# A change to a kernel

A Trainium2 kernel in raw Bass. Each change is traced through the code before it is run; then its result is given, and at the end why.

## The inputs

From the reference program:

~~~python
D_MODEL = 1024
BATCH = 1
SEQ = 512
DEPTH = 1
DEC_BATCH = 8
DEC_SEQ = 16
PAST_LEN = 1024
CHUNK = 64
CONV_W = 4
LRU_WIDTH = 1024
LRU_HEADS = 8
LRU_BLOCK = LRU_WIDTH // LRU_HEADS
LRU_C = 8.0
D_INNER = 2 * D_MODEL
SSD_HEAD_DIM = 64
SSD_HEADS = D_INNER // SSD_HEAD_DIM
SSD_GROUPS = 4
HEADS_PER_GROUP = SSD_HEADS // SSD_GROUPS
D_STATE = 128
SSD_CONV_DIM = D_INNER + 2 * SSD_GROUPS * D_STATE
N_BRANCH = 2
FFN_DIM = 2816
EPS = 1e-6
IN_COLS = 2 * LRU_WIDTH + D_INNER + SSD_CONV_DIM + SSD_HEADS + N_BRANCH * D_MODEL
kernel_name = 'hybrid_rglru_ssd_macaron_stream_step'
~~~

The reference program's inputs, by name, type and shape:

~~~text
x_prompt: float32 [1, 512, 1024]
x_sample: float32 [8, 16, 1024]
state_lru_conv: float32 [1, 8, 3, 1024]
state_lru_h: float32 [1, 8, 1024]
state_ssd_conv: float32 [1, 8, 3, 3072]
state_ssd_h: float32 [1, 8, 32, 64, 128]
norm_ffn1_g: float32 [1, 1024]
ffn1_w_up: float32 [1, 1024, 5632]
ffn1_w_down: float32 [1, 2816, 1024]
norm_mix_g: float32 [1, 1024]
w_in: float32 [1, 1024, 9248]
b_gate: float32 [1, 2048]
lru_conv_w: float32 [1, 4, 1024]
lru_conv_b: float32 [1, 1024]
lru_w_rg: float32 [1, 8, 128, 128]
lru_b_rg: float32 [1, 1024]
lru_w_ig: float32 [1, 8, 128, 128]
lru_b_ig: float32 [1, 1024]
lru_lambda: float32 [1, 1024]
ssd_conv_w: float32 [1, 4, 3072]
ssd_conv_b: float32 [1, 3072]
ssd_dt_bias: float32 [1, 32]
ssd_A_log: float32 [1, 32]
ssd_D: float32 [1, 32]
ssd_norm_g: float32 [1, 2048]
w_br_lru: float32 [1, 1024, 1024]
w_br_ssd: float32 [1, 2048, 1024]
w_out: float32 [1, 1024, 1024]
norm_ffn2_g: float32 [1, 1024]
ffn2_w_up: float32 [1, 1024, 5632]
ffn2_w_down: float32 [1, 2816, 1024]
norm_final_g: float32 [1024]
~~~

## The kernel

This version passes the check below. Parts that the changes do not touch are left out, as marked.

~~~python
from contextlib import ExitStack
import concourse.bass as bass
from concourse import mybir
F32 = mybir.dt.float32
F32R = mybir.dt.float32r
ACT = mybir.ActivationFunctionType
ALU = mybir.AluOpType
P = 128
D_MODEL = 1024
SEQ, DEC_B, DEC_L = 512, 8, 16
TOK = SEQ + DEC_B * DEC_L
HALF = TOK // 2
KT = D_MODEL // P
NT = TOK // P
# ... lines 15 to 17 left out
GROUPS, HPG = 4, 8
PAIRS = HPG // 2
D_INNER = 2048
CONV_TILES = KT + 24
COL_GATE, COL_Z, COL_XBC, COL_DT, COL_MIX = 1024, 2048, 4096, 7168, 7200
HIST = 3
EXT_P = HIST + SEQ
EXT = EXT_P + DEC_B * (HIST + DEC_L)
TAIL = HIST * (1 + DEC_B)
# ... lines 27 to 29 left out
UP_UNITS = [2 * n for n in FFN_GROUPS]
FFN_UNITS = sum(UP_UNITS) + 8 * len(FFN_GROUPS)
PRE_OUTS = 2 + 2 * NT
# ... lines 33 to 42 stand in the diff
U_END, O_FIN = U_FFN2 + FFN_UNITS, O_FFN2 + FFN_UNITS
V_SCW, V_SCB, V_LCB = 0, 96, 120
V_LCW, V_BR, V_BI, V_LAM, V_NF1, V_NMIX, V_NF2, V_SNG, V_BG = (128 + x for x in (0, 32, 40, 48, 56, 64, 72, 80, 96))
V_SET1 = 112
def norm_index(kind):
    return {"ffn1": 0, "mix": 1, "grp": 2, "ffn2": 2 + GROUPS}[kind]
SQ_FFN1, SQ_MIX, SQ_GRP, SQ_FFN2 = 0, KT, 2 * KT, 2 * KT + GROUPS * PAIRS
# ... lines 50 to 58 left out
SP, SP_GRP = 7, 4 * 7 + 6
DT_V, DT_A = 16, 8
N_PARAMS, N_CONST = 17, 18
SEMAPHORES = """const xin0 xin1 xin2 xin3 xin4 params w_in0 w_in1 w_hi_done w_lo_done out_ready out_free
# ... lines 63 to 69 stand in the diff
def halves(ap):
    return ap.rearrange("p (h c) -> p h c", h=2)
def sampled(ap):
    return ap.rearrange("p (b c) -> p b c", b=DEC_B)
def layer(nc, x_prompt, x_sample, state_lru_conv, state_lru_h, state_ssd_conv, state_ssd_h,
# ... lines 75 to 77 left out
          w_br_lru, w_br_ssd, w_out, norm_ffn2_g, ffn2_w_up, ffn2_w_down, norm_final_g,
# ... lines 79 to 81 left out
    with ctx:
        def sb(stack, name, shape, dt=F32):
            return stack.enter_context(nc.sbuf_tensor(name, shape, dt))
        s = {n: ctx.enter_context(nc.semaphore(n)) for n in SEMAPHORES}
        resid = sb(ctx, "resid", [P, KT, TOK])
        act_hi = sb(ctx, "act_hi", [P, KT, TOK], F32R)
        act_lo = sb(ctx, "act_lo", [P, KT, TOK], F32R)
# ... lines 89 to 108 left out
        rtmp = sb(ctx, "rtmp", [P, TOK])
# ... lines 110 to 116 left out
        with ExitStack() as sc:
            h_hi = sb(sc, "h_hi", [P, 8, TOK], F32R)
            h_lo = sb(sc, "h_lo", [P, 8, TOK], F32R)
            ff_t = sb(sc, "ff_t", [P, TOK])
            ff_a = sb(sc, "ff_a", [P, TOK])
            ff_h = sb(sc, "ff_h", [P, TOK])
            tail_rows = sb(sc, "tail_rows", [TAIL, CONV_TILES * P])
            htail_rows = sb(sc, "htail_rows", [1 + DEC_B, D_MODEL])
            g_fin = sb(sc, "g_fin", [P, D_MODEL])
            y_out = sb(sc, "y_out", [P, 2, D_MODEL])
            fin = sb(sc, "fin", [P, 8, NT])
        y_sq = squares[:, :, 0:512]
        mix = ExitStack()
        acc_ssd = sb(mix, "acc_ssd", [P, KT, TOK])
# ... lines 131 to 137 stand in the diff
        with ExitStack() as sc:
            w_gates = sb(sc, "w_gates", [P, 2, P])
            xc, t_r, t_i, l_a, l_t2, l_a2, l_u, g_2, g_q, g_t, h_seq = (
                sb(sc, n, [P, TOK]) for n in
# ... lines 142 to 156 left out
        xf = sb(mix, "xf", [P, PAIRS + 2, TOK])
        sz = sb(mix, "sz", [P, PAIRS, TOK])
# ... lines 159 to 173 left out
        with ExitStack() as sc:
            yn_hi = sb(sc, "yn_hi", [P, PAIRS, TOK], F32R)
            yn_lo = sb(sc, "yn_lo", [P, PAIRS, TOK], F32R)
        mix.close()
        pu = [ctx.enter_context(nc.psum_tensor(f"pu{i}", [P, 2, 512], F32)) for i in range(2)]
# ... lines 179 to 184 stand in the diff
            return pu[o % 2][:, :, 0:HALF]
        FFNS = ((U_FFN1, O_FFN1, 0, ffn1_w_up[0], ffn1_w_down[0]),
                (U_FFN2, O_FFN2, 22, ffn2_w_up[0], ffn2_w_down[0]))
        W_IN = w_in[0]
# ... lines 189 to 191 left out
        def ffn_plan(u, o, ci):
            for gi, n in enumerate(FFN_GROUPS):
# ... lines 194 to 197 left out
        def _(sp):
            def load(k, base, per, i, src, nk=KT, wide=False):
                side = (base + k) % 2
                if not (isinstance(i, int) and base + per * i + k < 2):
                    sp.wait_ge(s["w_lo_done"], per * i + (base + k - 1))
                dst = w_raw[:, side, 0:nk, :]
                if wide:
                    dst = w_raw[:, side, :, :].rearrange("p (k two) c -> p k (two c)", two=2)
                sp.dma_start(dst, src).then_inc(s[f"w_in{side}"], 16)
            def cols(w, c, k0=0, nk=KT, width=P):
                return w[k0 * P:(k0 + nk) * P, bass.ds(c, width)].rearrange("(k p) c -> p k c", p=P)
            def load_ffn(u, o, ci, w_up, w_down, first):
                tile0 = 0
                for gi, n, uu, _, _, ud, _ in ffn_plan(u, o, ci):
# ... lines 212 to 219 left out
                    with sp.Fori(0, KT // 2) as i:
                        for k in range(2):
                            load(k, ud, 2, i, cols(w_down, i * (2 * P) + k * P, tile0, n), n)
                    tile0 += n
            for t in range(NT):
                src = x_prompt[0, t * P:(t + 1) * P, :] if t < NT - 1 else x_sample.rearrange("b l d -> (b l) d")
                sp.dma_start(x_rows[:, t, :], src).then_inc(s[f"xin{t}"], 16)
            load_ffn(*FFNS[0], True)
            with sp.Fori(0, KT) as j:
                for k in range(2):
                    load(k, U_LRU, 2, j, cols(W_IN, j * P + k * COL_GATE))
            load(0, U_DT, 1, 0, cols(W_IN, COL_DT))
            with sp.Fori(0, GROUPS) as g:
                for k in range(PAIRS):
                    load(k, U_GRP, GRP_UNITS, g, cols(W_IN, g * 512 + (COL_XBC + k * P)))
# ... lines 235 to 249 stand in the diff
            load_ffn(*FFNS[1], False)
            for t in range(NT):
                sp.wait_ge(s["out_free"], O_FIN + t + 1)
                dst = y_prompt[0, t * P:(t + 1) * P, :] if t < NT - 1 else y_sample.rearrange("b l d -> (b l) d")
                sp.dma_start(dst, y_out[:, t % 2, :]).then_inc(s["y_dma"], 16)
                if t < NT - 1:
                    sp.wait_ge(s["y_dma"], 16 * (t + 1))
            sp.wait_ge(s["y_dma"], 16 * NT)
        @block.gpsimd
        def _(pool):
# ... lines 260 to 287 left out
            pool.wait_ge(s["out_free"], O_LRU)
            pool.dma_start(x_spill, resid[:, :, :].rearrange("p k t -> p (k t)")).then_inc(s["spill"], 16)
            pool.memset(ext[:, 0:HIST], 0.0).then_inc(s["hist_in"], 1)
            pool.memset(acc_ssd[:, 0, :], 0.0).then_inc(s["htail_in"], 1)
            pool.memset(acc_ssd[:, 1:KT, :], 0.0).then_inc(s["acc_zero"], 1)
            def history(n, c):
                pool.wait_ge(s["conv"], n * 7 + 1)
                dst = ext[:, EXT_P:EXT].rearrange("p (b c) -> p b c", b=DEC_B)[:, :, 0:HIST]
                src = hist[:, bass.ds(c, 1), :].rearrange("p o (b w) -> p (o b) w", b=DEC_B)
                pool.tensor_copy(dst, src).then_inc(s["hist_in"], 1)
            def last_rows(n, c):
                pool.wait_ge(s["ext_in"], n * 3 + 3)
                dst = tail[:, bass.ds(c, 1), :].rearrange("p o w -> p (o w)")
                pool.tensor_copy(dst[:, 0:HIST], ext[:, SEQ:EXT_P]).then_inc(s["tail_in"], 1)
                src = ext[:, EXT_P:EXT].rearrange("p (b c) -> p b c", b=DEC_B)[:, :, DEC_L:DEC_L + HIST]
                pool.tensor_copy(dst[:, HIST:TAIL].rearrange("p (b w) -> p b w", b=DEC_B), src).then_inc(s["tail_in"], 1)
                pool.wait_ge(s["tail_in"], n * 2 + 2)
            with pool.Fori(0, KT) as j:
                pool.wait_ge(s["gates_mm"], j + 1)
                pool.dma_start(w_gates[:, 0, :], lru_w_rg[0, bass.ds(j, 1)].rearrange("o i j -> i (o j)")).then_inc(s["wg_in"], 16)
                pool.dma_start(w_gates[:, 1, :], lru_w_ig[0, bass.ds(j, 1)].rearrange("o i j -> i (o j)")).then_inc(s["wg_in"], 16)
# ... lines 309 to 313 left out
                pool.tensor_copy(dst[:, 1:1 + DEC_B], h_seq[:, SEQ + DEC_L - 1:TOK:DEC_L]).then_inc(s["htail_in"], 1)
# ... lines 315 to 318 left out
            with pool.Fori(0, GROUPS) as g:
                pool.wait_ge(s["out_free"], g * GRP_OUTS + O_GRP)
                pool.dma_start(e_g[:, :], e_spill[bass.ds(g * HPG, HPG), :]).then_inc(s["eg_in"], 16)
                with nc.allow_non_contiguous_dma(reason="one number per head"):
                    pool.dma_start(d_g[:, :], ssd_D[0, bass.ds(g * HPG, HPG)].rearrange("(h o) -> h o", o=1)).then_inc(s["eg_in"], 16)
                pool.memset(ht[:, :, :], 0.0).then_inc(s["ht_zero"], 1)
                def load_state(qq):
                    for a in range(2):
                        pool.dma_start(h0[:, a, :, :], h_src[bass.ds(g * PAIRS + (2 * qq + a), 1)].rearrange(
                            "o r b n -> r (o b) n")).then_inc(s["h0_in"], 16)
# ... lines 329 to 334 left out
                for t in range(NT):
# ... lines 336 to 338 left out
                    for part, dst in ((da_hr, m_hi), (da_lo, m_lo)):
                        col = part[:, t, bass.ds(g * HPG, HPG)]
                        if part is da_hr:
                            col = col.bitcast(F32)
                        pool.tensor_tensor(dst[:, :, :], col.unsqueeze(2).to_broadcast([P, HPG, P]), le,
# ... lines 344 to 347 left out
                                   ALU.mult).then_inc(s["bseq"], 1)
                pool.wait_ge(s["hs_out"], g * 64 + 32)
# ... lines 350 to 355 stand in the diff
            pool.dma_start(lru_conv_p[0, 0], tail_rows[0:HIST, 0:D_MODEL]).then_inc(s["tails_out"], 16)
            pool.dma_start(ssd_conv_p[0, 0], tail_rows[0:HIST, D_MODEL:]).then_inc(s["tails_out"], 16)
            pool.dma_start(lru_conv_s[0].rearrange("b w c -> (b w) c"), tail_rows[HIST:TAIL, 0:D_MODEL]).then_inc(s["tails_out"], 16)
            pool.dma_start(ssd_conv_s[0].rearrange("b w c -> (b w) c"), tail_rows[HIST:TAIL, D_MODEL:]).then_inc(s["tails_out"], 16)
            pool.dma_start(lru_h_p[0], htail_rows[0:1, :]).then_inc(s["tails_out"], 16)
            pool.dma_start(lru_h_s[0], htail_rows[1:1 + DEC_B, :]).then_inc(s["tails_out"], 16)
            pool.dma_start(g_fin[:, :], norm_final_g.rearrange("(o d) -> o d", o=1).to_broadcast([P, D_MODEL])).then_inc(s["gfin"], 16)
# ... lines 363 to 365 left out
        def _(pe):
            def open_out(o):
                if not (isinstance(o, int) and o < 2):
                    pe.wait_ge(s["out_free"], o - 1)
            def products(dst, side, tiles, hi, lo, ready=None):
                n, at, ins = 3 * len(tiles), 0, None
                for k, c in tiles:
                    if ready:
                        ready(k)
                    for w, a in ((w_hi, hi), (w_hi, lo), (w_lo, hi)):
                        for h in range(2):
                            ins = pe.matmul(dst[:, h, :], w[:, side, c, :], a[:, k, h * HALF:(h + 1) * HALF],
                                            start=(at == 0), stop=(at == n - 1))
                        at += 1
                ins.then_inc(s["out_ready"], 1)
            def unit(ub, ob, per_u, per_o, i, hi, lo, nk=KT, ready=None):
                pe.wait_ge(s["w_lo_done"], i * per_u + (ub + 1))
                open_out(i * per_o + ob)
                products(out(ob), ub % 2, [(t, t) for t in range(nk)], hi, lo, ready)
# ... lines 385 to 392 left out
            def ffn(u, o, ci, sq0):
                norm_sum(sq0, KT)
                def cut(k):
                    pe.wait_ge(s["xl_done"], sq0 + (k + 1))
                for gi, n, uu, ou, cc, ud, od in ffn_plan(u, o, ci):
                    with pe.Fori(0, n) as i:
                        for k in range(2):
                            unit(uu + k, ou + k, 2, 2, i, act_hi, act_lo,
                                 ready=cut if gi == 0 and k == 0 else None)
# ... lines 402 to 431 left out
            with pe.Fori(0, KT) as j:
                for k in range(2):
                    unit(U_LRU + k, O_LRU + k, 2, 2, j, act_hi, act_lo,
                         ready=(lambda t: pe.wait_ge(s["xl_done"], SQ_MIX + t + 1)) if k == 0 else None)
# ... lines 436 to 457 left out
            with pe.Fori(0, GROUPS) as g:
                def grp_unit(k, nk=KT):
                    unit(U_GRP + k, O_GRP + k, GRP_UNITS, GRP_OUTS, g, act_hi, act_lo)
                def sv(t, step):
                    pe.wait_ge(s["ssd_v"], g * SV_GRP + (SV * t + step))
                def scores(t):
                    tile = slice(t * P, (t + 1) * P)
                    if t == 0:
                        pe.wait_ge(s["xb_out"], g * 6 + 6)
# ... lines 467 to 479 left out
                    else:
                        pe.wait_ge(s["hp_cp"], g + 1)
# ... lines 482 to 487 left out
                def inner(t):
# ... lines 489 to 493 left out
                    ins.then_inc(s["ssd_p"], 1)
                    for q in range(PAIRS):
# ... lines 496 to 501 stand in the diff
                for q in range(PAIRS):
                    c = q * (DEC_B + 1)
                    pe.matmul(pn[1][:, 0, c:c + DEC_B], sel[:, q, :], e_g[:, SEQ + DEC_L - 1:TOK:DEC_L],
                              start=True, stop=True)
# ... lines 506 to 514 stand in the diff
                    for q in range(PAIRS):
                        ins = pe.matmul(pn[0][:, 1, q * P:(q + 1) * P],
                                        ht[:, 2 * q:2 * q + 2, :].rearrange("n a b -> n (a b)"),
                                        xf[:, PAIRS + 1, t * P:(t + 1) * P], start=True, stop=True)
# ... lines 519 to 525 left out
                ins.then_inc(s["hp_mm"], 1)
                scores(NT - 1)
                inner(NT - 1)
                pe.wait_ge(s["bseq"], g + 1)
# ... lines 530 to 543 stand in the diff
                                            xf[:, PAIRS + 1, c:c + DEC_L], start=True, stop=True)
# ... lines 545 to 551 stand in the diff
                            ins = pe.matmul(pu[o % 2][:, b, :], xdd[:, 2 * q:2 * q + 2, :].rearrange("p h d -> p (h d)"),
# ... lines 553 to 572 stand in the diff
                         ready=(lambda t: pe.wait_ge(s["ml_done"], t + 1)) if k == 0 else None)
            for a in range(4):
                o = O_TAIL + a
# ... lines 576 to 585 left out
            pe.wait_ge(s["out_free"], O_FIN)
# ... lines 587 to 593 left out
        def _(act):
            def cut_weights(u, per, i):
                side = u % 2
                act.wait_ge(s[f"w_in{side}"], i * (8 * per) + 16 * (u // 2 + 1))
                act.activation(w_hi[:, side, :, :], w_raw[:, side, :, :], ACT.Copy).then_inc(s["w_hi_done"], 1)
            def take(u, o, per_u, per_o, i, ahead=True):
                act.wait_ge(s["out_ready"], i * per_o + (o + 1))
                if ahead:
                    cut_weights(u + 2, per_u, i)
            def norm(n, sq0, src, count, scale, ready):
                for k in range(count):
                    ready(k)
                    if k >= 2:
                        act.wait_ge(s["sq_summed"], sq0 + (k - 1))
                    act.activation(squares[:, k % 2, :], src[:, k, :], ACT.Square).then_inc(s["sq_done"], 1)
                act.wait_ge(s["sq_summed"], sq0 + count)
                act.activation(halves(rtmp[:, :]), pn[0][:, :, 0:HALF], ACT.Ln, scale=scale,
                               bias=eps_col[:, 0:1]).then_inc(s["rs_act"], 1)
                act.wait_ge(s["rs_act"], n * 2 + 1)
                act.activation(rstd[:, :], rtmp[:, :], ACT.Exp, scale=-0.5).then_inc(s["rs_act"], 1)
# ... lines 614 to 617 left out
            def ffn(u, o, ci, n_norm, sq0, final):
                norm(n_norm, sq0, resid, KT, 1.0 / D_MODEL, lambda k: act.wait_ge(s["out_free"], o))
                norm_cut(sq0, KT, act_hi)
                for gi, n, uu, ou, cc, ud, od in ffn_plan(u, o, ci):
                    with act.Fori(0, n) as i:
                        take(uu, ou, 2, 2, i)
                        act.activation(halves(ff_t[:, :]), out(ou), ACT.Tanh, scale=0.5).then_inc(s["ff_th"], 1)
                        take(uu + 1, ou + 1, 2, 2, i)
                        act.wait_ge(s["out_free"], i * 2 + (ou + 2))
                        act.activation(feature_tile(h_hi, i), ff_h[:, :], ACT.Copy).then_inc(s["ff_hi"], 1)
# ... lines 628 to 638 left out
            for src, t, r in rows:
                act.dma_start(vec_rows[r:r + src.shape[0], t, :], src).then_inc(s["params"], 16)
            act.dma_start(hist_rows[:, 0:D_MODEL], state_lru_conv[0].rearrange("b w c -> (b w) c")).then_inc(s["params"], 16)
            act.dma_start(hist_rows[:, D_MODEL:], state_ssd_conv[0].rearrange("b w c -> (b w) c")).then_inc(s["params"], 16)
# ... lines 643 to 654 left out
            act.activation(lam_t[:, 1, :], lam_t[:, 0, :], ACT.Exp, scale=-1.0).then_inc(s["start_a"], 1)
# ... lines 656 to 658 left out
            norm(1, SQ_MIX, resid, KT, 1.0 / D_MODEL, lambda k: act.wait_ge(s["out_free"], O_LRU))
            norm_cut(SQ_MIX, KT, act_hi)
            def to_ext(o, per_o, i, n):
                act.wait_ge(s["hist_in"], n + 2)
                act.activation(ext[:, HIST:HIST + HALF], pu[o % 2][:, 0, 0:HALF], ACT.Copy).then_inc(s["ext_in"], 1)
                act.activation(ext[:, HIST + HALF:EXT_P], pu[o % 2][:, 1, 0:SEQ - HALF], ACT.Copy).then_inc(s["ext_in"], 1)
                act.activation(ext[:, EXT_P:EXT].rearrange("p (b c) -> p b c", b=DEC_B)[:, :, HIST:],
                               sampled(pu[o % 2][:, 1, SEQ - HALF:HALF]), ACT.Copy).then_inc(s["ext_in"], 1)
            with act.Fori(0, KT) as j:
# ... lines 668 to 674 left out
                act.activation(halves(g_2[:, :]), out(O_LRU + 1), ACT.Square).then_inc(s["lru_a"], 1)
                act.wait_ge(s["gates_mm"], j + 2)
                act.activation(halves(t_r[:, :]), pn[0][:, :, 0:HALF], ACT.Tanh, scale=0.5,
                               bias=v(j + V_BR)).then_inc(s["lru_a"], 1)
                act.activation(halves(t_i[:, :]), pn[1][:, :, 0:HALF], ACT.Tanh, scale=0.5,
                               bias=v(j + V_BI)).then_inc(s["lru_a"], 1)
                lv(LV_Q)
                act.activation(g_t[:, :], g_q[:, :], ACT.Tanh, scale=GELU_C).then_inc(s["lru_a"], 1)
                lv(LV_LA)
                act.activation(l_a[:, :], t_r[:, :], ACT.Exp).then_inc(s["lru_a"], 1)
                act.activation(l_t2[:, :], t_r[:, :], ACT.Tanh).then_inc(s["lru_a"], 1)
# ... lines 686 to 688 left out
                act.activation(l_u[:, :], l_t2[:, :], ACT.Sqrt, scale=-1.0).then_inc(s["lru_a"], 1)
            take(U_DT, O_DT, 1, 1, 0)
            act.wait_ge(s["out_free"], O_DT + 1)
            act.activation(dt_e[:, :], dt_x[:, :], ACT.Abs).then_inc(s["dt_a"], 1)
            act.wait_ge(s["dt_a"], 1)
            act.activation(dt_e[:, :], dt_e[:, :], ACT.Exp, scale=-1.0).then_inc(s["dt_a"], 1)
# ... lines 695 to 699 left out
            act.wait_ge(s["dt_v"], 14)
            act.activation(da_hr[:, :, :], da_col[:, :, :], ACT.Copy).then_inc(s["dt_a"], 1)
            act.wait_ge(s["dt_p"], 2)
# ... lines 703 to 752 stand in the diff
                    take(U_OUT + k, O_OUT + k, 2, 2, i)
            ffn(U_FFN2, O_FFN2, 22, 2 + GROUPS, SQ_FFN2, True)
# ... lines 755 to 763 left out
        def _(dve):
            def stt(dst, a, scalar, b, op0, op1):
                return dve.scalar_tensor_tensor(out=dst, in0=a, scalar=scalar, in1=b, op0=op0, op1=op1)
            def cut_weights(u, per, i):
                side = u % 2
                dve.wait_ge(s["w_hi_done"], i * per + (u + 1))
                dve.tensor_tensor(w_lo[:, side, :, :], w_raw[:, side, :, :], w_hi[:, side, :, :].bitcast(F32),
                                  ALU.subtract).then_inc(s["w_lo_done"], 1)
            def take(u, o, per_u, per_o, i, ahead=True):
                if ahead:
                    cut_weights(u + 2, per_u, i)
                dve.wait_ge(s["out_ready"], i * per_o + (o + 1))
            def norm(n, sq0, src, count, scale, gain, hi, lo):
                dve.wait_ge(s["rs_act"], n * 2 + 2)
                var, r, t = rvar[:, :], rstd[:, :], rtmp[:, :]
                steps = [lambda: dve.tensor_scalar(halves(var), pn[0][:, :, 0:HALF], scale, EPS, ALU.mult, ALU.add),
                         lambda: dve.tensor_tensor(t, var, r, ALU.mult),
                         lambda: dve.tensor_tensor(t, t, r, ALU.mult),
                         lambda: dve.tensor_scalar(t, t, -0.5, 1.5, ALU.mult, ALU.add),
                         lambda: dve.tensor_tensor(r, r, t, ALU.mult)]
                for j, step in enumerate(steps):
                    step().then_inc(s["rs_step"], 1)
                    dve.wait_ge(s["rs_step"], n * 5 + (j + 1))
                def rest(k):
                    dve.wait_ge(s["xh_done"], sq0 + (k + 1))
                    dve.tensor_tensor(lo[:, k, :], squares[:, k % 2, :], hi[:, k, :].bitcast(F32),
                                      ALU.subtract).then_inc(s["xl_done"], 1)
                for k in range(count):
                    if k >= 2:
                        rest(k - 2)
                        dve.wait_ge(s["xl_done"], sq0 + (k - 1))
                    stt(squares[:, k % 2, :], src[:, k, :], v(gain(k)), r, ALU.mult, ALU.mult).then_inc(s["xn_done"], 1)
                for k in range(count - 2, count):
                    rest(k)
            def ffn(u, o, ci, n_norm, sq0, gain, final):
                norm(n_norm, sq0, resid, KT, 1.0 / D_MODEL, lambda k: gain + k, act_hi, act_lo)
                for gi, n, uu, ou, cc, ud, od in ffn_plan(u, o, ci):
                    with dve.Fori(0, n) as i:
                        take(uu, ou, 2, 2, i)
                        dve.wait_ge(s["ff_th"], i + (cc + 1))
                        stt(halves(ff_a[:, :]), halves(ff_t[:, :]), 1.0, out(ou), ALU.add, ALU.mult).then_inc(s["out_free"], 1)
                        take(uu + 1, ou + 1, 2, 2, i)
                        dve.wait_ge(s["out_free"], i * 2 + (ou + 1))
                        dve.tensor_tensor(halves(ff_h[:, :]), halves(ff_a[:, :]), out(ou + 1), ALU.mult).then_inc(s["out_free"], 1)
# ... lines 808 to 834 left out
            dve.tensor_copy(hist[:, :, :].rearrange("p (b c) w -> p b (c w)", b=2), pu[0][:, :, 0:384]).then_inc(s["out_free"], 1)
            dve.wait_ge(s["out_ready"], 2 * NT + 2)
            chained("start_v", 0, dve.tensor_copy(vec[:, :], pu[1][:, 0, 0:240]), 1)
            dve.tensor_copy(h0_lru[:, :, :].rearrange("p k b -> p (k b)"), pu[1][:, 1, 0:KT * DEC_B]).then_inc(s["out_free"], 1)
# ... lines 839 to 855 left out
            def convolve(dst, n, per_o, i, o, w, step, bias):
                dve.wait_ge(s["ext_in"], n * 3 + 3)
                es_ = ext[:, EXT_P:EXT].rearrange("p (b c) -> p b c", b=DEC_B)
                dp, ds = dst[:, 0:SEQ], sampled(dst[:, SEQ:TOK])
                dve.tensor_scalar(dp, ext[:, 0:SEQ], v(w), v(bias), ALU.mult, ALU.add).then_inc(s["out_free"], 1)
# ... lines 861 to 869 left out
            with dve.Fori(0, KT) as j:
# ... lines 871 to 887 left out
                stt(halves(g_t[:, :]), halves(g_t[:, :]), 1.0, out(O_LRU + 1), ALU.add, ALU.mult).then_inc(s["out_free"], 1)
# ... lines 889 to 901 left out
                dve.wait_ge(s["out_free"], j * 2 + (O_LRU + 2))
                done(stt(feature_tile(resid, j), g_t[:, :], 0.5, h_seq[:, :], ALU.mult, ALU.mult))
            take(U_DT, O_DT, 1, 1, 0)
            dve.tensor_scalar(halves(dt_x[:, :]), out(O_DT)[0:HEADS], head_vec[:, 0:1], None, ALU.add).then_inc(s["out_free"], 1)
# ... lines 906 to 925 left out
            with dve.Fori(0, GROUPS) as g:
# ... lines 927 to 931 left out
                    dve.wait_ge(s["ssd_a"], g * (SA * NT) + (SA * t + step))
                def sv(t, step):
# ... lines 934 to 939 stand in the diff
                    convolve(xf[:, k, :], g * 6 + (KT + k), GRP_OUTS, g, O_GRP + k, c + V_SCW, 24, c + V_SCB)
                    dve.wait_ge(s["xb_th"], g * 6 + (k + 1))
# ... lines 942 to 947 stand in the diff
                    sa(t, SA_BT)
                    done(dve.tensor_tensor(cbm[:, :], pn[0][:, 1, P:2 * P], le_mask[:, t // (NT - 1), :], ALU.mult))
                    x_tok = pn[0][:, 0, :].rearrange("p (h d) -> p h d", h=HPG)
                    done(dve.tensor_tensor(xd[:, :, :], x_tok, per_head(dt_col[:, t, bass.ds(g * HPG, HPG)]), ALU.mult))
                    done(dve.tensor_tensor(xdd[:, :, :], x_tok, per_head(dd_col[:, t, bass.ds(g * HPG, HPG)]), ALU.mult))
# ... lines 953 to 967 stand in the diff
                            for a in range(2):
                                q = 2 * qq + a
                                dec = eq[:, q * (DEC_B + 1):q * (DEC_B + 1) + DEC_B]
# ... lines 971 to 981 stand in the diff
                    done(dve.tensor_tensor(yv, pn[0][:, 1, :], es, ALU.mult))
                    sv(t, SV_T1)
                    done(dve.tensor_tensor(yv, yv, pn[0][:, 0, :], ALU.add))
                    sv(t, SV_T2)
                    for q in range(PAIRS):
                        c = q * (DEC_B + 1) + DEC_B
                        ins = stt(xf[:, q, tile], xf[:, q, tile], eq[:, c:c + 1], y_t[:, q, :], ALU.mult, ALU.add)
                    done(ins)
                    if t < NT - 1:
                        done(dve.tensor_tensor(ht[:, :, :], ht[:, :, :], per_head(e_tot[:, t, bass.ds(g * HPG, HPG)]), ALU.mult))
# ... lines 992 to 994 left out
                        done(dve.tensor_tensor(hv, hv, pn[1][:, 1, :], ALU.add))
                    if t == NT - 2:
                        dve.wait_ge(s["hp_mm"], g + 1)
                        dve.tensor_copy(hp_rows[:, :, :].rearrange("p q n -> p (q n)"), pn[1][:, 1, :]).then_inc(s["hp_cp"], 1)
# ... lines 999 to 1032 stand in the diff
                dve.tensor_tensor(act_lo[:, k, :], resid[:, k, :], act_hi[:, k, :].bitcast(F32), ALU.subtract).then_inc(s["ml_done"], 1)
            dve.wait_ge(s["reload"], 16)
            dve.wait_ge(s["ml_done"], KT)
            with dve.Fori(0, KT // 2) as i:
                for k in range(2):
                    take(U_OUT + k, O_OUT + k, 2, 2, i)
                    stt(halves(feature_tile(resid, i * 2 + k)), out(O_OUT + k), 0.5,
                        halves(feature_tile(x_res, i * 2 + k)), ALU.mult, ALU.add).then_inc(s["out_free"], 1)
            for a in range(5):
                o = O_TAIL + a
                dve.wait_ge(s["out_ready"], o + 1)
                dst, rows_ = (tail_rows[:, a * D_MODEL:(a + 1) * D_MODEL], TAIL) if a < 4 else (htail_rows[:, :], 1 + DEC_B)
                dve.tensor_copy(dst.rearrange("p (b c) -> p b c", b=2), pu[o % 2][0:rows_, :, :]).then_inc(s["out_free"], 1)
            ffn(U_FFN2, O_FFN2, 22, 2 + GROUPS, SQ_FFN2, V_NF2, True)
            dve.wait_ge(s["gfin"], 16)
            for t in range(NT):
# ... lines 1049 to 1059 left out
                stt(y_out[:, t % 2, :].rearrange("p (b c) -> p b c", b=2), pu[(O_FIN + t) % 2][:, :, :], f[5],
                    g_fin[:, :].rearrange("p (b c) -> p b c", b=2), ALU.mult, ALU.mult).then_inc(s["out_free"], 1)
# ... lines 1062 to 1085 left out
~~~

## The check

Each version is built for the chip and then run in the instruction-level simulator with its race detector on. The run must end, and the outputs must be finite and agree with the reference within bounds. A version can fail by a data race, a semaphore race, a deadlock, NaN or inf, wrong values, a read of memory that it has not written, or a refusal by the build. The simulator fills memory that was never written with NaN and refuses most reads of bytes that still belong to an earlier tile.

## Change 1, to the kernel above

~~~diff
--- before.py
+++ after.py
@@ -33,10 +33,15 @@
 U_FFN1, O_FFN1 = 0, PRE_OUTS
 U_LRU, O_LRU = U_FFN1 + FFN_UNITS, O_FFN1 + FFN_UNITS
 U_DT, O_DT = U_LRU + 2 * KT, O_LRU + 2 * KT
-GRP_UNITS, GRP_OUTS = 14, 26
+GRP_UNITS, GRP_OUTS = 18, 30
+UG_Z, UG_MIX, UG_BR = 6, 10, 14
+OG_Z = 6
+OG_MIX = (10, 15, 20, 21)
+OG_OLD, OG_NEW = (11, 16), (13, 18)
+OG_BR = 22
 U_GRP, O_GRP = U_DT + 1, O_DT + 1
 U_MRG, O_MRG = U_GRP + GROUPS * GRP_UNITS, O_GRP + GROUPS * GRP_OUTS
-U_OUT, O_OUT = U_MRG + 3 * KT, O_MRG + 3 * KT
+U_OUT, O_OUT = U_MRG + KT, O_MRG + KT
 O_TAIL = O_OUT + KT
 TAIL_OUTS = 5
 U_FFN2, O_FFN2 = U_OUT + KT, O_TAIL + TAIL_OUTS
@@ -63,7 +68,7 @@
 sq_done sq_summed rs_act rs_step xn_done xh_done xl_done ff_th ff_hi ff_lo start_v start_a
 hist_in ext_in conv tail_in wg_in gates_mm lru_v lru_a htail_in spill e_out eg_in
 dt_v dt_a dt_p gtr xb_th xb_out z_th z_out eq_mm eq_cp m_built ht_zero ssd_p ssd_a ssd_v bseq
-h0_in hs_step hs_out hp_mm hp_cp hp_out yz acc_zero mg_a mg_v yl_hi_done yl_lo_done
+h0_in hs_step hs_out hp_mm hp_cp hp_out yz acc_zero gate_th gate_out gate_in mg_b mg_v yl_hi_done yl_lo_done
 mh_done ml_done reload tails_out gfin fin_a fin_v y_dma""".split()
 def feature_tile(buf, i):
     return buf[:, bass.ds(i, 1), :].rearrange("p o n -> p (o n)")
@@ -131,7 +136,8 @@
         with ExitStack() as mrg:
             yl_hi = sb(mrg, "yl_hi", [P, KT, TOK], F32R)
             yl_lo = sb(mrg, "yl_lo", [P, KT, TOK], F32R)
-            m_t, m_a, m_b = (sb(mrg, n, [P, TOK]) for n in ("m_t", "m_a", "m_b"))
+            gates = sb(mrg, "gates", [P, 2, 2 * TOK])
+            m_a, m_b = (sb(mrg, n, [P, TOK]) for n in ("m_a", "m_b"))
         with ExitStack() as ob:
             x_res = sb(ob, "x_res", [P, KT, TOK])
         ext = sb(mix, "ext", [P, EXT])
@@ -179,6 +185,8 @@
         pn = [ctx.enter_context(nc.psum_tensor(f"pn{i}", [P, 2, 512], F32)) for i in range(2)]
         x_spill = nc.dram_tensor("x_spill", [P, KT * TOK], F32, kind="Internal").ap()
         e_spill = nc.dram_tensor("e_spill", [HEADS, TOK], F32, kind="Internal").ap()
+        gate_spill = nc.dram_tensor("gate_spill", [KT, P, 2 * TOK], F32, kind="Internal").ap()
+        gate_buf = (rtmp[:, :], ext[:, HIST:HIST + TOK], ext[:, HIST:HIST + TOK], rtmp[:, :])
         def v(col, n=1):
             return vec[:, bass.ds(col, n)]
         def out(o):
@@ -235,15 +243,21 @@
                 for k in range(2):
                     load(4 + k, U_GRP, GRP_UNITS, g, cols(W_IN, g * P + (COL_XBC + D_INNER + k * 512)))
                 for k in range(PAIRS):
-                    load(6 + k, U_GRP, GRP_UNITS, g, cols(W_IN, g * 512 + (COL_Z + k * P)))
+                    load(UG_Z + k, U_GRP, GRP_UNITS, g, cols(W_IN, g * 512 + (COL_Z + k * P)))
+                for f in range(4):
+                    m, kind = divmod(f, 2)
+                    load(UG_MIX + f, U_GRP, GRP_UNITS, g, cols(W_IN, g * 256 + (COL_MIX + kind * D_MODEL + m * P)))
                 for r in range(4):
                     src = w_br_ssd[0][bass.ds(g * 512, 512), 256 * r:256 * (r + 1)].rearrange("(k p) c -> p k c", p=P)
-                    load(10 + r, U_GRP, GRP_UNITS, g, src, wide=True)
+                    load(UG_BR + r, U_GRP, GRP_UNITS, g, src, wide=True)
+            sp.wait_ge(s["gate_out"], GROUPS * 64)
             with sp.Fori(1, KT // 2 + 1) as i1:
                 for m in range(2):
-                    load(3 * m, U_MRG - 6, 6, i1, cols(W_IN, i1 * 256 + (COL_MIX - 256 + m * P)))
-                    load(3 * m + 1, U_MRG - 6, 6, i1, cols(W_IN, i1 * 256 + (COL_MIX + D_MODEL - 256 + m * P)))
-                    load(3 * m + 2, U_MRG - 6, 6, i1, cols(w_br_lru[0], i1 * 256 + (m * P - 256)))
+                    load(m, U_MRG - 2, 2, i1, cols(w_br_lru[0], i1 * 256 + (m * P - 256)))
+                for m in range(2):
+                    sp.wait_ge(s["mg_v"], i1 * 2 + (m - 1))
+                    sp.dma_start(gates[:, m, :], gate_spill[bass.ds(i1 * 2 + (m - 2), 1)].rearrange(
+                        "o p t -> p (o t)")).then_inc(s["gate_in"], 16)
             with sp.Fori(0, KT // 2) as i:
                 for k in range(2):
                     load(k, U_OUT, 2, i, cols(w_out[0], i * 256 + k * P))
@@ -350,6 +364,7 @@
                 load_state(1)
                 pool.wait_ge(s["hs_out"], g * 64 + 64)
                 pool.wait_ge(s["hp_out"], g * 16 + 16)
+                pool.wait_ge(s["gate_out"], g * 64 + 48)
             pool.wait_ge(s["out_free"], O_OUT)
             pool.dma_start(x_res[:, :, :].rearrange("p k t -> p (k t)"), x_spill).then_inc(s["reload"], 16)
             pool.wait_ge(s["out_free"], O_TAIL + TAIL_OUTS)
@@ -496,6 +511,8 @@
                         ins = pe.matmul(pn[1][:, 0, q * P:(q + 1) * P], sel[:, q, :], e_g[:, t * P:(t + 1) * P],
                                         start=True, stop=True)
                     ins.then_inc(s["ssd_p"], 1)
+                def gate_unit(f):
+                    unit(U_GRP + UG_MIX + f, O_GRP + OG_MIX[f], GRP_UNITS, GRP_OUTS, g, act_hi, act_lo)
                 for k in range(PAIRS + 2):
                     grp_unit(k)
                 pe.wait_ge(s["eg_in"], g * 32 + 32)
@@ -506,9 +523,13 @@
                     ins = pe.matmul(pn[1][:, 0, c + DEC_B:c + DEC_B + 1], sel[:, q, :], d_g[:, :],
                                     start=True, stop=True)
                 ins.then_inc(s["eq_mm"], 1)
+                grp_unit(UG_Z)
                 for t in range(NT - 1):
                     scores(t)
-                    grp_unit(PAIRS + 2 + t)
+                    if t < NT - 2:
+                        grp_unit(UG_Z + t + 1)
+                    else:
+                        gate_unit(0)
                     inner(t)
                     if t == 0:
                         pe.wait_ge(s["ht_zero"], g + 1)
@@ -530,14 +551,14 @@
                 for qq in range(2):
                     pe.wait_ge(s["h0_in"], g * 64 + 32 * (qq + 1))
                     for a in range(2):
-                        o = O_GRP + 10 + 4 * qq + a
+                        o = O_GRP + OG_OLD[qq] + a
                         open_out(g * GRP_OUTS + o)
                         for b in range(DEC_B):
                             ins = pe.transpose(pu[o % 2][:, b // 4, (b % 4) * P:(b % 4 + 1) * P], h0[:, a, b, :], ident[:, :])
                         ins.then_inc(s["out_ready"], 1)
                     for a in range(2):
                         q = 2 * qq + a
-                        pe.wait_ge(s["out_free"], g * GRP_OUTS + (O_GRP + 10 + 4 * qq + a + 1))
+                        pe.wait_ge(s["out_free"], g * GRP_OUTS + (O_GRP + OG_OLD[qq] + a + 1))
                         for b in range(DEC_B):
                             c = SEQ + b * DEC_L
                             ins = pe.matmul(pn[0][:, 1, q * P + b * DEC_L:q * P + (b + 1) * DEC_L], h0_t[:, a, b, :],
@@ -545,7 +566,7 @@
                     if qq == 1:
                         ins.then_inc(s["ssd_p"], 1)
                     for a in range(2):
-                        o = O_GRP + 12 + 4 * qq + a
+                        o = O_GRP + OG_NEW[qq] + a
                         open_out(g * GRP_OUTS + o)
                         q = 2 * qq + a
                         for b in range(2):
@@ -553,20 +574,21 @@
                                             b_seq[:, 4 * b:4 * b + 4, :].rearrange("p b n -> p (b n)"),
                                             start=True, stop=True)
                         ins.then_inc(s["out_ready"], 1)
+                    gate_unit(1 + qq)
                 norm_sum(g * PAIRS + SQ_GRP, PAIRS)
-                pe.wait_ge(s["xl_done"], g * PAIRS + (SQ_GRP + PAIRS))
+                gate_unit(3)
                 for r in range(4):
-                    pe.wait_ge(s["w_lo_done"], g * GRP_UNITS + (U_GRP + 10 + r + 1))
+                    pe.wait_ge(s["w_lo_done"], g * GRP_UNITS + (U_GRP + UG_BR + r + 1))
                     for m in range(2):
-                        o = O_GRP + 18 + 2 * r + m
+                        o = O_GRP + OG_BR + 2 * r + m
                         open_out(g * GRP_OUTS + o)
-                        products(out(o), (U_GRP + 10 + r) % 2, [(k, 2 * k + m) for k in range(PAIRS)], yn_hi, yn_lo)
+                        products(out(o), (U_GRP + UG_BR + r) % 2, [(k, 2 * k + m) for k in range(PAIRS)], yn_hi, yn_lo,
+                                 ready=(lambda k: pe.wait_ge(s["xl_done"], g * PAIRS + (SQ_GRP + k + 1)))
+                                 if r == 0 and m == 0 else None)
             with pe.Fori(0, KT // 2) as i:
                 for m in range(2):
-                    for k in range(2):
-                        unit(U_MRG + 3 * m + k, O_MRG + 3 * m + k, 6, 6, i, act_hi, act_lo)
-                    pe.wait_ge(s["yl_lo_done"], KT)
-                    unit(U_MRG + 3 * m + 2, O_MRG + 3 * m + 2, 6, 6, i, yl_hi, yl_lo)
+                    unit(U_MRG + m, O_MRG + m, 2, 2, i, yl_hi, yl_lo,
+                         ready=(lambda t: pe.wait_ge(s["yl_lo_done"], t + 1)) if m == 0 else None)
             with pe.Fori(0, KT // 2) as i:
                 for k in range(2):
                     unit(U_OUT + k, O_OUT + k, 2, 2, i, act_hi, act_lo,
@@ -703,50 +725,76 @@
             act.activation(dd_col[:, :, :].rearrange("p t h -> p (t h)"), pn[1][:, 0, 0:NT * HEADS], ACT.Exp).then_inc(s["dt_a"], 1)
             act.activation(e_tot[:, :, :].rearrange("p t h -> p (t h)"), pn[1][:, 1, 0:(NT - 1) * HEADS], ACT.Exp).then_inc(s["dt_a"], 1)
             with act.Fori(0, GROUPS) as g:
+                def silu_z(q):
+                    k = UG_Z + q
+                    take(U_GRP + k, O_GRP + k, GRP_UNITS, GRP_OUTS, g)
+                    act.wait_ge(s["out_free"], g * GRP_OUTS + (O_GRP + k))
+                    act.activation(halves(rtmp[:, :]), out(O_GRP + k), ACT.Tanh, scale=0.5).then_inc(s["z_th"], 1)
+                def gate(f):
+                    m, kind = divmod(f, 2)
+                    o = O_GRP + OG_MIX[f]
+                    take(U_GRP + UG_MIX + f, o, GRP_UNITS, GRP_OUTS, g)
+                    act.wait_ge(s["out_free"], g * GRP_OUTS + o)
+                    if f > 0:
+                        act.wait_ge(s["gate_out"], g * 64 + 16 * f)
+                    act.activation(halves(gate_buf[f]), out(o), ACT.Tanh, scale=0.5,
+                                   bias=v(g * 2 + (V_BG + kind * KT + m))).then_inc(s["gate_th"], 1)
+                def gate_store(f):
+                    m, kind = divmod(f, 2)
+                    act.wait_ge(s["out_free"], g * GRP_OUTS + (O_GRP + OG_MIX[f] + 1))
+                    act.dma_start(gate_spill[bass.ds(g * 2 + m, 1), :, kind * TOK:(kind + 1) * TOK].rearrange(
+                        "o p t -> p (o t)"), gate_buf[f]).then_inc(s["gate_out"], 16)
                 for k in range(PAIRS + 2):
                     take(U_GRP + k, O_GRP + k, GRP_UNITS, GRP_OUTS, g)
                     to_ext(O_GRP + k, GRP_OUTS, g, g * 6 + (KT + k))
                     act.wait_ge(s["conv"], g * 42 + (7 * (KT + k + 1) + 1))
                     act.activation(rtmp[:, :], xf[:, k, :], ACT.Tanh).then_inc(s["xb_th"], 1)
+                act.wait_ge(s["xb_out"], g * 6 + 6)
+                silu_z(0)
                 for t in range(NT):
                     act.wait_ge(s["ssd_p"], g * SP_GRP + (SP * t + SP_CB))
                     act.activation(b_tok[:, :], pn[0][:, 1, 0:P], ACT.Copy).then_inc(s["ssd_a"], 1)
                     act.wait_ge(s["ssd_p"], g * SP_GRP + (SP * t + SP_SEG))
                     act.activation(lmat[:, :, :].rearrange("p (b h) l -> p b (h l)", b=2), pn[1][:, :, :],
                                    ACT.Exp).then_inc(s["ssd_a"], 1)
-                    if t < NT - 1:
-                        k = PAIRS + 2 + t
-                        take(U_GRP + k, O_GRP + k, GRP_UNITS, GRP_OUTS, g)
-                        act.activation(halves(rtmp[:, :]), out(O_GRP + k), ACT.Tanh, scale=0.5).then_inc(s["z_th"], 1)
+                    if t < NT - 2:
+                        silu_z(t + 1)
+                    elif t == NT - 2:
+                        gate(0)
                     act.wait_ge(s["ssd_p"], g * SP_GRP + (SP * t + SP_E))
                     act.activation(es, pn[1][:, 0, :], ACT.Copy).then_inc(s["ssd_a"], 1)
                     if t == NT - 2:
+                        gate_store(0)
                         act.wait_ge(s["hp_cp"], g + 1)
                         act.dma_start(hp_dst[:, bass.ds(g * PAIRS, PAIRS), :], hp_rows[:, :, :]).then_inc(s["hp_out"], 16)
                 for qq in range(2):
                     for a in range(2):
-                        act.wait_ge(s["out_free"], g * GRP_OUTS + (O_GRP + 12 + 4 * qq + a + 1))
+                        act.wait_ge(s["out_free"], g * GRP_OUTS + (O_GRP + OG_NEW[qq] + a + 1))
                         act.dma_start(h_dst[bass.ds(g * PAIRS + (2 * qq + a), 1)].rearrange("o r b n -> r (o b) n"),
                                       h0[:, a, :, :]).then_inc(s["hs_out"], 16)
-                norm(g + 2, g * PAIRS + SQ_GRP, xf, PAIRS, 0.25 / 512,
-                     lambda k: act.wait_ge(s["yz"], g * PAIRS + (k + 1)))
+                    if qq == 0:
+                        gate(1)
+                        gate_store(1)
+                def squared(k):
+                    act.wait_ge(s["yz"], g * PAIRS + (k + 1))
+                    if k == 2:
+                        gate(2)
+                        gate_store(2)
+                norm(g + 2, g * PAIRS + SQ_GRP, xf, PAIRS, 0.25 / 512, squared)
                 norm_cut(g * PAIRS + SQ_GRP, PAIRS, yn_hi)
+                gate(3)
+                gate_store(3)
                 for r in range(4):
-                    take(U_GRP + 10 + r, O_GRP + 18 + 2 * r + 1, GRP_UNITS, GRP_OUTS, g)
+                    take(U_GRP + UG_BR + r, O_GRP + OG_BR + 2 * r + 1, GRP_UNITS, GRP_OUTS, g)
+                act.wait_ge(s["gate_out"], g * 64 + 64)
             act.wait_ge(s["out_free"], O_MRG)
             for k in range(KT):
                 act.activation(yl_hi[:, k, :], resid[:, k, :], ACT.Copy).then_inc(s["yl_hi_done"], 1)
             with act.Fori(0, KT // 2) as i:
                 for m in range(2):
-                    for k, col in enumerate((V_BG, V_BG + KT)):
-                        take(U_MRG + 3 * m + k, O_MRG + 3 * m + k, 6, 6, i)
-                        act.activation(halves(m_t[:, :]), out(O_MRG + 3 * m + k), ACT.Tanh, scale=0.5,
-                                       bias=v(i * 2 + (col + m))).then_inc(s["mg_a"], 1)
-                        if k == 0:
-                            act.wait_ge(s["out_free"], i * 6 + (O_MRG + 3 * m + 1))
-                    take(U_MRG + 3 * m + 2, O_MRG + 3 * m + 2, 6, 6, i)
+                    take(U_MRG + m, O_MRG + m, 2, 2, i)
             for k in range(KT):
-                act.wait_ge(s["mg_v"], KT + 1)
+                act.wait_ge(s["mg_v"], k + 3)
                 act.activation(act_hi[:, k, :], resid[:, k, :], ACT.Copy).then_inc(s["mh_done"], 1)
             with act.Fori(0, KT // 2) as i:
                 for k in range(2):
@@ -934,6 +982,15 @@
                     dve.wait_ge(s["ssd_v"], g * SV_GRP + (SV * t + step))
                 def per_head(ap):
                     return ap.unsqueeze(2).to_broadcast([P, HPG, HD])
+                def silu_z(q):
+                    k = UG_Z + q
+                    take(U_GRP + k, O_GRP + k, GRP_UNITS, GRP_OUTS, g)
+                    dve.wait_ge(s["z_th"], g * PAIRS + (q + 1))
+                    stt(halves(sz[:, q, :]), halves(rtmp[:, :]), 1.0, out(O_GRP + k), ALU.add, ALU.mult).then_inc(s["out_free"], 1)
+                def gate(f):
+                    take(U_GRP + UG_MIX + f, O_GRP + OG_MIX[f], GRP_UNITS, GRP_OUTS, g)
+                    dve.wait_ge(s["gate_th"], g * 4 + (f + 1))
+                    dve.tensor_scalar(gate_buf[f], gate_buf[f], 1.0, None, ALU.add).then_inc(s["out_free"], 1)
                 for k in range(PAIRS + 2):
                     take(U_GRP + k, O_GRP + k, GRP_UNITS, GRP_OUTS, g)
                     c = g * PAIRS + k if k < PAIRS else g + (16 + 4 * (k - PAIRS))
@@ -942,6 +999,7 @@
                     stt(xf[:, k, :], rtmp[:, :], 1.0, xf[:, k, :], ALU.add, ALU.mult).then_inc(s["xb_out"], 1)
                 dve.wait_ge(s["eq_mm"], g + 1)
                 dve.tensor_copy(eq[:, :], pn[1][:, 0, 0:PAIRS * (DEC_B + 1)]).then_inc(s["eq_cp"], 1)
+                silu_z(0)
                 for t in range(NT):
                     tile = slice(t * P, (t + 1) * P)
                     sp_(t, SP_CB)
@@ -953,15 +1011,14 @@
                     sa(t, SA_L)
                     sv(t, SV_CBM)
                     done(dve.tensor_tensor(lmat[:, :, :], lmat[:, :, :], cbm[:, :].unsqueeze(1).to_broadcast([P, HPG, P]), ALU.mult))
-                    if t < NT - 1:
-                        k = PAIRS + 2 + t
-                        take(U_GRP + k, O_GRP + k, GRP_UNITS, GRP_OUTS, g)
-                        dve.wait_ge(s["z_th"], g * PAIRS + (t + 1))
-                        stt(halves(sz[:, t, :]), halves(rtmp[:, :]), 1.0, out(O_GRP + k), ALU.add, ALU.mult).then_inc(s["out_free"], 1)
+                    if t < NT - 2:
+                        silu_z(t + 1)
+                    elif t == NT - 2:
+                        gate(0)
                     else:
                         for qq in range(2):
                             for a in range(2):
-                                o = O_GRP + 10 + 4 * qq + a
+                                o = O_GRP + OG_OLD[qq] + a
                                 dve.wait_ge(s["out_ready"], g * GRP_OUTS + (o + 1))
                                 dve.tensor_copy(h0_t[:, a, :, :].rearrange("p (c b) n -> p c (b n)", c=2),
                                                 pu[o % 2][:, :, :]).then_inc(s["out_free"], 1)
@@ -971,11 +1028,13 @@
                                 dve.tensor_tensor(h0[:, a, :, :], h0[:, a, :, :],
                                                   dec.unsqueeze(2).to_broadcast([P, DEC_B, NS]), ALU.mult).then_inc(s["hs_step"], 1)
                             for a in range(2):
-                                o = O_GRP + 12 + 4 * qq + a
+                                o = O_GRP + OG_NEW[qq] + a
                                 dve.wait_ge(s["out_ready"], g * GRP_OUTS + (o + 1))
                                 dve.wait_ge(s["hs_step"], g * 4 + (2 * qq + a + 1))
                                 hv = h0[:, a, :, :].rearrange("p (c b) n -> p c (b n)", c=2)
                                 dve.tensor_tensor(hv, hv, pu[o % 2][:, :, :], ALU.add).then_inc(s["out_free"], 1)
+                            if qq == 0:
+                                gate(1)
                     sp_(t, SP_YO)
                     sa(t, SA_ES)
                     yv = y_t.rearrange("p q l -> p (q l)")
@@ -999,34 +1058,33 @@
                 sv(NT - 1, SV_Y)
                 for q in range(PAIRS):
                     dve.tensor_tensor(xf[:, q, :], xf[:, q, :], sz[:, q, :], ALU.mult).then_inc(s["yz"], 1)
+                gate(2)
                 norm(g + 2, g * PAIRS + SQ_GRP, xf, PAIRS, 0.25 / 512, lambda k: g * PAIRS + (V_SNG + k), yn_hi, yn_lo)
+                gate(3)
                 dve.wait_ge(s["acc_zero"], 1)
                 for r in range(4):
                     for m in range(2):
-                        o = O_GRP + 18 + 2 * r + m
+                        o = O_GRP + OG_BR + 2 * r + m
                         if m == 1:
-                            cut_weights(U_GRP + 12 + r, GRP_UNITS, g)
+                            cut_weights(U_GRP + UG_BR + 2 + r, GRP_UNITS, g)
                         dve.wait_ge(s["out_ready"], g * GRP_OUTS + (o + 1))
                         acc = halves(acc_ssd[:, 2 * r + m, :])
                         dve.tensor_tensor(acc, acc, out(o), ALU.add).then_inc(s["out_free"], 1)
+            for k in range(2):
+                dve.memset(m_a[:, k:k + 1], 0.0).then_inc(s["mg_v"], 1)
             for k in range(KT):
                 dve.wait_ge(s["yl_hi_done"], k + 1)
                 dve.tensor_tensor(yl_lo[:, k, :], resid[:, k, :], yl_hi[:, k, :].bitcast(F32), ALU.subtract).then_inc(s["yl_lo_done"], 1)
             dve.wait_ge(s["yl_lo_done"], KT)
-            dve.memset(m_a[:, 0:1], 0.0).then_inc(s["mg_v"], 1)
             with dve.Fori(0, KT // 2) as i:
                 for m in range(2):
-                    take(U_MRG + 3 * m, O_MRG + 3 * m, 6, 6, i)
-                    dve.wait_ge(s["mg_a"], i * 4 + (2 * m + 1))
-                    dve.wait_ge(s["mg_v"], i * 2 + (m + 1))
-                    dve.tensor_scalar(m_a[:, :], m_t[:, :], 1.0, None, ALU.add).then_inc(s["out_free"], 1)
-                    take(U_MRG + 3 * m + 1, O_MRG + 3 * m + 1, 6, 6, i)
-                    dve.wait_ge(s["mg_a"], i * 4 + (2 * m + 2))
-                    stt(m_b[:, :], m_t[:, :], 1.0, feature_tile(acc_ssd, i * 2 + m), ALU.add, ALU.mult).then_inc(s["out_free"], 1)
-                    take(U_MRG + 3 * m + 2, O_MRG + 3 * m + 2, 6, 6, i)
-                    dve.wait_ge(s["out_free"], i * 6 + (O_MRG + 3 * m + 2))
-                    dve.tensor_tensor(halves(m_a[:, :]), halves(m_a[:, :]), out(O_MRG + 3 * m + 2), ALU.mult).then_inc(s["out_free"], 1)
-                    dve.wait_ge(s["out_free"], i * 6 + (O_MRG + 3 * m + 3))
+                    dve.wait_ge(s["gate_in"], i * 32 + 16 * (m + 1))
+                    dve.wait_ge(s["mg_v"], i * 2 + (m + 2))
+                    dve.tensor_tensor(m_b[:, :], gates[:, m, TOK:], feature_tile(acc_ssd, i * 2 + m), ALU.mult).then_inc(s["mg_b"], 1)
+                    take(U_MRG + m, O_MRG + m, 2, 2, i)
+                    dve.tensor_tensor(halves(m_a[:, :]), halves(gates[:, m, 0:TOK]), out(O_MRG + m), ALU.mult).then_inc(s["out_free"], 1)
+                    dve.wait_ge(s["out_free"], i * 2 + (O_MRG + m + 1))
+                    dve.wait_ge(s["mg_b"], i * 2 + (m + 1))
                     dve.tensor_tensor(feature_tile(resid, i * 2 + m), m_a[:, :], m_b[:, :], ALU.add).then_inc(s["mg_v"], 1)
             for k in range(KT):
                 dve.wait_ge(s["mh_done"], k + 1)
~~~

### Trace

1. Hunks in order.
- Constants: GRP_UNITS 14→18, GRP_OUTS 26→30, the new UG_/OG_ offsets, and U_OUT/O_OUT now one merge unit per tile.
- Semaphores: `mg_a` goes; `gate_th gate_out gate_in mg_b` come.
- SBUF: `m_t` goes; `gates` [P,2,1280] comes.
- DRAM and aliases: `gate_spill`, and `gate_buf` over `rtmp` and `ext`.
- SP: gate weights load inside the group; merge loads shrink; two gate reads per trip.
- Pool: a `gate_out` wait at the end of each group.
- PE: gate units at four places; per-tile waits before the branch products and the merge.
- ACT: `silu_z`, `gate`, `gate_store`; the merge only takes.
- DVE: its own `silu_z` and `gate`; the merge multiplies from `gates`.

2. Output numbering. With NT = 5, the group's outs are 0–5 conv, 6 z0, 7, 8, 9 z1–z3 (t = 0, 1, 2), 10 gate 0 (t = 3), 11–12 OLD0, 13–14 NEW0, 15 gate 1, 16–17 OLD1, 18–19 NEW1, 20 gate 2, 21 gate 3, 22–29 branch. That is 30, equal to GRP_OUTS. PE issues them and DVE frees them in this order, so each `open_out(o)` at `o - 1` frees the same-parity bank's prior user. The numbering closes.

3. Weight units: 0–5, z 6–9, mix 10–13, branch 14–17, which is 18. Each ACT and DVE `take` cuts u + 2: z3 cuts 11, gates 0–3 cut 12–15, branch r cuts 16 + r. In the last group, 18 and 19 become U_MRG and U_MRG + 1. The merge load at i1 = 1 has unit U_MRG − 2 + 2 + m. The indices agree.

4. Does `sp.wait_ge(s["gate_out"], GROUPS * 64)` deadlock with the cut of U_MRG? ACT issues `gate_store(3)` before the branch takes, and that store needs only out 21 freed by DVE's `gate(3)`. SP has already issued the branch loads. No cycle.

5. Deadlock around gate 2. ACT runs it inside `squared(2)` after yz + 3. PE issues `gate_unit(2)` before `norm_sum`, and DVE issues all four `yz` first. DVE's cut of unit 14 needs ACT's take at gate 2, which waits only for out_ready. Gate 3 follows `norm_cut` on ACT and `norm` on DVE, and PE issues it after `norm_sum`. All orders match.

6. Is `rtmp` safe? silu 0 waits `xb_out` g*6 + 6, so the conv readers are done. silu q waits for the previous out to be freed. Gate 0 waits out_free 10, after z3's read. The norm's Ln comes after gate 1, whose `gate_out` g*64 + 16 wait covers store 0. Gate 3 comes after `norm_cut`, whose body is left out. The next group starts after `gate_out` g*64 + 64.

7. Is `ext` safe? `gate_buf` spans columns 3 to 642 of 667, leaving the zero columns alone. Gate 2 waits for store 1. The next group's ACT writes wait for 64, and Pool's end wait at 48 covers store 2. Where `last_rows` and `history` are called is left out, so Pool's exact place cannot be checked.

8. Gate stores on one semaphore: store f is issued only after `gate(f)` has waited for 16*f, and the group ends at 64. Only one DMA on `gate_out` is in flight, so the waits at 16, 32, 48 and 64 each have one meaning. This closes by the waits.

9. Gate reads on `gate_in`. SP runs, for m = 0 and 1: `sp.wait_ge(s["mg_v"], i1 * 2 + (m - 1))`, then `sp.dma_start(gates[:, m, :], ...).then_inc(s["gate_in"], 16)`. At i1 = 1 the thresholds are 1 and 2. DVE supplies both at once, through two `memset` instructions with `.then_inc(s["mg_v"], 1)` before any merge work. Nothing between the two issues waits on `gate_in`, so both DMAs can be in flight.

10. DVE's consumer at i = 0, m = 0 is `dve.wait_ge(s["gate_in"], i * 32 + 16 * (m + 1))`, that is ≥ 16. Can the second DMA's increments meet it? The Trainium skill's page on DMA: Bandwidth & Descriptors states that the 16 comes as separate engine completions, and that with two DMAs in flight on one semaphore a partial wait can pass before the first has landed. Sixteen may be, say, 10 from DMA 0 and 6 from DMA 1. `gates[:, 0, TOK:]` is then read while being written.

11. Does the common SP queue order them? The same page says completion is not FIFO per issuing engine, so it does not. Nor does the DVE side delay DMA 1: the first real `mg_v` increment (value 3) comes only after the ≥ 16 wait, while DMA 1 needs just 2.

12. Middle trip. At i1 = 2, m = 0 the threshold is `mg_v` 3, reached after tile 0's addition. Tile 1's DMA from the first trip (bringing the total to 32) need not have finished, since DVE's wait for 32 comes next. DVE's wait for 32 can therefore also be met partly by the third DMA. The last trip (i1 = 4) repeats the pattern at 112. Only the final wait at 128 is a full count.

13. Do the older semaphores rely on such partial counts? The row loads use separate `xin{t}`, weight sides use `w_in0` and `w_in1`, `h0_in` and `eg_in` are waited for in full pairs, and `y_dma` is serialised by waits. None gives cover for `gate_in`.

14. Space: the merge scope is acc_ssd 20480 + yl 40960 + gates 10240 + m_a and m_b 5120 = 76800 bytes. The closed FFN scope at the same base already takes over 81000. No overflow. What older group buffers lie under the longer scope depends on omitted lines, so a race with an outstanding state store is not judged.

15. Remaining merge arithmetic: m_b is gate times acc_ssd, guarded by `mg_v` i*2 + m + 2, and the sum waits for `mg_b` and out_free. ACT's `mg_v` k + 3 matches two memsets plus tile k. The gate columns and bias indices reproduce the former ones.

16. Weighing: the deadlock, index and space suspicions close. The fault is `gate_in`: the first DVE wait at 16 can be met by increments of two unordered DMAs. It is structural, present from the first merge trip. The forecast is a semaphore race there; the data race on `gates` is its consequence and ranks second.

Verdict before the run: it fails with a semaphore race (chance of passing: 14 in 100).

### Result

The version failed with a semaphore race.

~~~text
SemaphoreRace: DVE (I-8042) waits for semaphore $163 gate_in >= 16, which can be met by SP (I-436) (incremented it to 16) and also by SP (I-442) (incremented it to 32): on hardware the wait may pass after either.
~~~

## Trying a fix

Steps 9 to 12 found this fault: DVE I-8042 waits for `gate_in` >= 16, while SP I-436 raises it to 16 and SP I-442 to 32, with neither read ordered behind the wait or behind the other. One repair is one count per half of `gates`; one semaphore for each `m` keeps both reads free to overlap.

~~~diff
--- before.py
+++ after.py
@@ -69,5 +69,5 @@
 hist_in ext_in conv tail_in wg_in gates_mm lru_v lru_a htail_in spill e_out eg_in
 dt_v dt_a dt_p gtr xb_th xb_out z_th z_out eq_mm eq_cp m_built ht_zero ssd_p ssd_a ssd_v bseq
-h0_in hs_step hs_out hp_mm hp_cp hp_out yz acc_zero gate_th gate_out gate_in mg_b mg_v yl_hi_done yl_lo_done
+h0_in hs_step hs_out hp_mm hp_cp hp_out yz acc_zero gate_th gate_out gate_in0 gate_in1 mg_b mg_v yl_hi_done yl_lo_done
 mh_done ml_done reload tails_out gfin fin_a fin_v y_dma""".split()
 def feature_tile(buf, i):
@@ -258,5 +258,5 @@
                     sp.wait_ge(s["mg_v"], i1 * 2 + (m - 1))
                     sp.dma_start(gates[:, m, :], gate_spill[bass.ds(i1 * 2 + (m - 2), 1)].rearrange(
-                        "o p t -> p (o t)")).then_inc(s["gate_in"], 16)
+                        "o p t -> p (o t)")).then_inc(s[f"gate_in{m}"], 16)
             with sp.Fori(0, KT // 2) as i:
                 for k in range(2):
@@ -1079,5 +1079,5 @@
             with dve.Fori(0, KT // 2) as i:
                 for m in range(2):
-                    dve.wait_ge(s["gate_in"], i * 32 + 16 * (m + 1))
+                    dve.wait_ge(s[f"gate_in{m}"], i * 16 + 16)
                     dve.wait_ge(s["mg_v"], i * 2 + (m + 2))
                     dve.tensor_tensor(m_b[:, :], gates[:, m, TOK:], feature_tile(acc_ssd, i * 2 + m), ALU.mult).then_inc(s["mg_b"], 1)
~~~

Each semaphore now has one read in flight. The next read on it needs `mg_v` at 3 or 4, which DVE gives only after its wait for 16 on that half; later trips repeat this, ending at 64. One more semaphore stays within the 256 on the core, of which some are reserved. The remaining risk is a fault later in the merge that the first message hid, such as `m_b` lying over a group buffer whose last user is in left-out lines. Passing is likelier than not. Chance of passing: 84 in 100.

The patched version passed the check.

The pass confirms that a count for each half of `gates` removes the race and that no second fault stood behind it in the check; a chip was not tried. The patch cures the fault and adds no order: both reads of a trip can still be in flight. It gives up one more semaphore and no part of the change. The printed code shows no other place with this slip.

## Why change 1 failed

The rule is that a wait on a semaphore must not be one that either of two unordered increments can meet. It comes from the message, and the Trainium skill's DMA page gives its ground. Before the change the merge took its gate values from PSUM through `m_t`, ordered by `mg_a`, so no DMA count stood there. That page reports stale partitions from such sharing, so the result on a chip could be wrong too.

The trace in hindsight. The forecast was right, and steps 9 to 11 decided it. Step 12 recounts correctly: waits up to 112 can be mixed, and 128 is the full total of eight reads. Step 5 is too narrow in one clause: ACT's `take` waits for `out_ready` and then, in `cut_weights`, for the weight load on `w_in0` or `w_in1`; that adds no cycle, since SP loads unit 14 once unit 12 is cut, at gate 0. The patched version, which differs only in the `gate_in` semaphores, shows that the numbering, deadlock and space doubts do not fail the check. Steps 6, 7 and 14 met left-out lines (the `norm_cut` body, the calls of `history` and `last_rows`, older group buffers); the verdict did not rest on them. The data race ranked second is the same early read, which the split semaphores remove.

To carry over. When a change adds DMA reads into two buffer slots that share one semaphore, and the consumer waits for the first alone, check whether the second is ordered after that wait or after the first read's completion. If it is ordered after neither, a semaphore per slot, as with `w_in0` and `w_in1`, keeps each count to one transfer; a single wait for the full count of both is sound as well.
